# A change to a kernel

A Trainium2 kernel in Tile. Each change is traced through the code before it is run; then its result is given, and at the end why.

## The inputs

From the reference program:

~~~python
D_MODEL = 1024
BATCH = 1
SEQ = 1024
DEPTH = 1
DEC_BATCH = 8
DEC_SEQ = 1
PAST_LEN = 2048
PAGE_SIZE = 128
HEAD_DIM = 64
HEADS_PER_GROUP = 4
DIL_GROUPS = ((128, 1), (512, 4), (2048, 16))
N_ATTN_HEADS = HEADS_PER_GROUP * len(DIL_GROUPS)
QKV_W = N_ATTN_HEADS * HEAD_DIM
ATTN_OUT = HEADS_PER_GROUP * HEAD_DIM
Q_BLOCK = 128
NUM_BUCKETS = 32
MAX_DISTANCE = 2048
D_INNER = 2 * D_MODEL
SSD_HEAD_DIM = 64
SSD_HEADS = D_INNER // SSD_HEAD_DIM
SSD_GROUPS = 8
D_STATE = 128
D_CONV = 4
CONV_DIM = D_INNER + 2 * SSD_GROUPS * D_STATE
SSD_CHUNK = 128
D_FF = 4 * D_MODEL
EPS = 1e-6
N_IN = 3 * QKV_W + D_INNER + CONV_DIM + SSD_HEADS + 2 * D_MODEL
kernel_name = 'hybrid_dilated_attn_ssd_decoder_step'
~~~

The reference program's inputs, by name, type and shape:

~~~text
x_prompt: float32 [1, 1024, 1024]
x_sample: float32 [8, 1, 1024]
cache_kv_g0: float32 [1, 8, 128, 2, 4, 64]
cache_kv_g1: float32 [1, 8, 512, 2, 4, 64]
cache_kv_g2: float32 [1, 8, 2048, 2, 4, 64]
state_ssm: float32 [1, 8, 32, 64, 128]
state_conv: float32 [1, 8, 3, 4096]
c_prompt: float32 [1, 1024]
c_sample: float32 [8, 1024]
rel_bias: float32 [32, 12]
w_ada: float32 [1, 1024, 6144]
b_ada: float32 [1, 6144]
norm1_g: float32 [1, 1024]
norm2_g: float32 [1, 1024]
w_in: float32 [1, 1024, 10528]
conv_w: float32 [1, 4, 4096]
conv_b: float32 [1, 4096]
dt_bias: float32 [1, 32]
a_log: float32 [1, 32]
d_skip: float32 [1, 32]
ssd_norm_g: float32 [1, 2048]
w_o_attn: float32 [1, 256, 1024]
w_o_ssd: float32 [1, 2048, 1024]
w_out: float32 [1, 1024, 1024]
w_up: float32 [1, 1024, 4096]
w_down: float32 [1, 4096, 1024]
final_g: float32 [1024]
~~~

## The kernel

This version passes the check below. Parts that the changes do not touch are left out, as marked.

~~~python
import math
from contextlib import ExitStack
import concourse.bass as bass
import concourse.tile as tile
from concourse import mybir
F32 = mybir.dt.float32
F32R = mybir.dt.float32r
I32 = mybir.dt.int32
AF = mybir.ActivationFunctionType
OP = mybir.AluOpType
AX = mybir.AxisListType
PSUM = bass.MemoryType.PSUM
DRAM = bass.MemoryType.DRAM
D = 1024
S = 1024
NB = 8
NT = S + NB
CH = [(0, 384), (384, 384), (768, 264)]
GROUPS = [(128, 1), (512, 4), (2048, 16)]
EPS = 1e-6
CKB = (19, 10)
Q_C, K_C, V_C, Z_C, X_C, B_C, C_C, DT_C, GA_C, GS_C = (
    0, 768, 1536, 2304, 4352, 6400, 7424, 8448, 8480, 9504)
R_BADA, R_N1, R_N2, R_CB, R_SG = 0, 48, 56, 64, 96
def dap(src, offset, ap):
    return bass.AP(tensor=src.tensor, offset=src.offset + offset, ap=ap)
def trunk(tc, I, O):
    nc = tc.nc
    ctx = ExitStack()
    with ctx:
        _trunk(ctx, tc, nc, I, O)
def _trunk(ctx, tc, nc, I, O):
    V, A, P, T = nc.vector, nc.scalar, nc.gpsimd, nc.tensor
    dma = nc.sync.dma_start
    ctx.enter_context(tc.manual_schedule(engines={mybir.EngineType.PE}))
    consts = ctx.enter_context(tc.tile_pool(name="consts", bufs=1))
    dram = ctx.enter_context(tc.tile_pool(name="dram", bufs=1, space=DRAM))
    psum = ctx.enter_context(tc.tile_pool(name="psum", bufs=1, space=PSUM))
    wp = ctx.enter_context(tc.tile_pool(name="wp", bufs=1))
    hp_ = ctx.enter_context(tc.tile_pool(name="hp", bufs=1))
    def ps_mm():
        return psum.tile([128, 512], F32, name="mm", tag="mm", bufs=3)
    def ps_():
        return psum.tile([128, 512], F32, name="ps", tag="ps", bufs=5)
    def h_tiles(halo=0):
        return tuple([[hp_.tile([128, nt + (halo if ci else 0)], F32R, name=p, tag=f"{p}{ci}", bufs=8)
                       for ci, (_, nt) in enumerate(CH)] for _ in range(8)] for p in ('hh', 'hl'))
    def chs(t):
        return [t[:, t0:t0 + nt] for t0, nt in CH]
# ... lines 50 to 54 left out
    def load_raw(src, r0, kt, c0, n, pool=None, bufs=None):
        if not pool:
            raws.append(raws.pop(0))
            pool, bufs = raws[-1]
        raw = pool.tile([128, 512], F32, name="wraw", tag="wraw", bufs=bufs)
        raw = raw[:, :kt * n].rearrange("p (a b) -> p a b", a=kt)
        cols = src.shape[1]
        lastw[0] = dma(raw, dap(src, r0 * cols + c0, [[cols, 128], [128 * cols, kt], [1, n]]))
        return raw
    def load_w(src, r0, kt, c0, n, side=False, into=None, raw=None):
# ... lines 65 to 68 left out
        elif side:
            hi = wp.tile([128, 256], F32R, name="shi", tag="shi", bufs=2)
            lo = wp.tile([128, 256], F32R, name="slo", tag="slo", bufs=2)
        else:
            hi = wp.tile([128, 512], F32R, name="whi", tag="whi", bufs=4)
            lo = wp.tile([128, 512], F32R, name="wlo", tag="wlo", bufs=4)
        hi, lo = (x[:, :kt * n].rearrange("p (a b) -> p a b", a=kt) for x in (hi, lo))
        A.copy(hi, raw)
        P.tensor_tensor(lo, raw, hi, op=OP.subtract)
        return hi, lo
    class Dense:
        def __init__(self, src, r0, c0, n, x, evac, pre=None, halo=0):
            self.a = (src, r0, c0, n, x, evac, pre)
            self.halo = halo
            self.units = self.raw = None
        def fetch(self, kt=4):
            if self.raw is None:
                src, r0, c0, n, x, *_ = self.a
                nk = self.nk = len(x[0]) if isinstance(x, tuple) else 8
                self.kt = kt
                self.raw = [load_raw(src, r0 + 128 * k, min(kt, nk - k), c0, n) for k in range(0, nk, kt)]
        def load(self, into=None, kt=4):
            if self.units is None:
                self.fetch(kt)
                src, r0, c0, n, *_ = self.a
                self.units = [None] * self.nk
                for i, raw in enumerate(self.raw):
                    k = i * self.kt
                    u = min(self.kt, self.nk - k)
                    hi, lo = load_w(src, 0, u, c0, n, into=into[i] if into else None, raw=raw)
                    self.units[k:k + u] = [(hi[:, i, :], lo[:, i, :]) for i in range(u)]
# ... lines 100 to 124 left out
    def rest(n):
        t = clock[0] + n
        while clock[0] < t:
            yield 'wait'
    def pump(n):
        done = 0
        while n > 0:
            for g in list(sides):
                r = next(g, 'end')
                if r == 'end':
                    sides.remove(g)
                if r != 'wait':
                    break
            else:
                return done
            n -= 1
            done += 1
        return done
    def drain():
        while sides:
            clock[0] += 1
            pump(2)
    nxt = []
    def run(jobs, pace=0.0, after=None, ahead=1):
        credit = 0.0
        jobs = list(jobs)
        for i, job in enumerate(jobs):
            job.load()
# ... lines 153 to 163 left out
                pump(k)
    cst = consts.tile([128, 257], F32, name="cst")
    dma(cst, I['c_masks'])
    ident, tri, ones = cst[:, :128], cst[:, 128:256], cst[:, 256:]
    vecT = consts.tile([128, 112], F32, name="vecT")
    cwT = consts.tile([128, 4, 32], F32, name="cwT")
    mod = consts.tile([128, 48, 9], F32, name="mod")
    cT = consts.tile([128, 8, 9], F32, name="cT")
    A1 = consts.tile([128, 8, 9], F32, name="A1")
    dtk = consts.tile([128, 9, 32], F32, name="dtk")
    acs = consts.tile([128, 8, 32], F32, name="acs")
    dcy = consts.tile([128, 8, 32], F32, name="dcy")
    cdk = consts.tile([128, 8, 32], F32, name="cdk")
    dsel = consts.tile([128, 16, 17], F32, name="dsel")
    att_d = dram.tile([3, 2, NT, 132], F32, name="att_d")
    xT_d = dram.tile([8, 128, NT], F32, name="xT_d")
    rep1_d = dram.tile([12, 384], F32, name="rep1_d")
    rep_d = dram.tile([12, 128, 384], F32, name="rep_d")
    qkv_d = dram.tile([3, 8, 768], F32, name="qkv_d")
    bc_d = dram.tile([8, 2, 8, 128], F32, name="bc_d")
    ac_d = dram.tile([2, 32, 1024], F32, name="ac_d")
    HALO = 4
    hx_ = h_tiles(HALO)
    hh, hl = hx_
    h_ = tuple([[t[:, HALO if ci else 0:] for ci, t in enumerate(r)] for r in x] for x in hx_)
    def rsqrt_cols(y, v, t):
        V.tensor_scalar(y.bitcast(I32), v.bitcast(I32), -0.5, 1597463007.0, op0=OP.mult, op1=OP.add)
        for _ in range(3):
            V.tensor_tensor(t, v, y, op=OP.mult)
            V.scalar_tensor_tensor(t, t, -0.5, y, op0=OP.mult, op1=OP.mult)
            V.scalar_tensor_tensor(y, t, 1.5, y, op0=OP.add, op1=OP.mult)
    class Mod:
        def __init__(self, q, pool, bufs):
            self.q, self.pool, self.bufs = q, pool, bufs
            self.r = {}
        def raw(self, k):
            if k < 8:
                r = self.r[k] = self.pool.tile([128, 2048], F32, name="wada", tag="wada", bufs=self.bufs)
                lastw[0] = dma(r, dap(w_ada, 128 * k * 6 * D + 2048 * self.q, [[6 * D, 128], [1, 2048]]))
        def steps(self, slow=False):
# ... lines 204 to 220 left out
            m = self.pool.tile([128, 512], F32, name="m4", tag="m4", bufs=1)
# ... lines 222 to 226 left out
            for i in range(4):
                T.transpose(pt[:, i * 128:(i + 1) * 128], m[:, i * 128:(i + 1) * 128], ident)
            f0 = 16 * self.q
            V.tensor_tensor(mod[:, f0:f0 + 16, :].rearrange("p (j i) c -> p j i c", i=4),
                            pt.rearrange("p (i j c) -> p j i c", i=4, j=4)[:, :, :, :9],
                            vecT[:, R_BADA + f0:R_BADA + f0 + 16].rearrange("p (j i) -> p j i", i=4)[:, :, :, None]
                            .to_broadcast([128, 4, 4, 9]), op=OP.add)
            yield
    def rstd_cols(sq, scale, eps, pool):
        ps = ps_()
        for i in range(3):
            T.matmul(ps[:, i:i + 1], sq[:, i * 128:(i + 1) * 128], ones, start=True, stop=True)
        r = pool.tile([128, 3, 3], F32, name="rstd", tag="rstd", bufs=2)
        V.tensor_scalar(r[:, 1], ps[:, :3], scale, eps, op0=OP.mult, op1=OP.add)
        rsqrt_cols(r[:, 0], r[:, 1], r[:, 2])
        return r[:, 0]
    qk_cm = [tc.tile_pool(name="qka", bufs=1), tc.tile_pool(name="qkb", bufs=1, side="right")]
    qk = [qk_cm[0].__enter__(), None]
    dr_cm = tc.tile_pool(name="dr", bufs=1)
    dr = dr_cm.__enter__()
    dtraw = dr.tile([32, NT], F32, name="dtraw")
    def dt_evac(ci, t0, nt, ps):
        V.tensor_copy(dtraw[:, t0:t0 + nt], ps[:32, :nt])
    dj = Dense(w_in, 0, DT_C, 32, h_, dt_evac)
    p0_cm = tc.tile_pool(name="p0", bufs=1)
    p0 = p0_cm.__enter__()
    px_cm = tc.tile_pool(name="px", bufs=1)
    px = px_cm.__enter__()
    WADA = 4
    def xt_tile():
        return px.tile([128, 1024], F32, name="xt", tag="xt", bufs=5)
    def xT_tile(dt=F32):
        return px.tile([128, 768 if dt == F32 else 1024], dt, name="xT", tag="xT", bufs=4)
# ... lines 260 to 263 left out
    def load_x(ci):
        for j in range(3 * ci, 3 * ci + 3):
            x = xt_tile()
            if j < 8:
                dma(x, I['x_prompt'][0, j * 128:(j + 1) * 128, :])
            else:
                dma(x[:8], I['x_sample'].rearrange("b o d -> (b o) d"))
            xt.append(x)
# ... lines 272 to 280 left out
    ss = p0.tile([128, 9], F32, name="ss")
    V.memset(ss, 1.0)
    rs = p0.tile([128, 2, 9], F32, name="rs")
    load_x(0)
    next(mod0)
    th = xt_tile()[:9]
    A.activation(th, c9, AF.Tanh, scale=0.5)
    V.scalar_tensor_tensor(c9, th, 1.0, c9, op0=OP.add, op1=OP.mult)
    ps = ps_()
    for k in range(8):
        T.transpose(ps[:, k * 9:k * 9 + 9], c9[:, k * 128:(k + 1) * 128], ident[:9, :9])
    A.mul(cT, ps[:, :72].rearrange("p (k c) -> p k c", c=9), 0.5)
    ps = ps_()
    T.transpose(ps[:, :112], v1, ident[:112, :112])
    T.transpose(ps[:, 128:256], v2, ident)
    V.tensor_copy(vecT, ps[:, :112])
    A.mul(cwT, ps[:, 128:256].rearrange("p (k f) -> p k f", k=4), 0.5)
    A.mul(vecT[:, R_CB:R_CB + 32], vecT[:, R_CB:R_CB + 32], 0.5)
    xn = {}
    def make_x(ci):
# ... lines 301 to 306 left out
        c3 = slice(3 * ci, 3 * ci + 3)
        V.tensor_scalar(ss[:, c3], ss[:, c3], 1.0 / D, EPS, op0=OP.mult, op1=OP.add)
        rsqrt_cols(rs[:, 0, c3], ss[:, c3], rs[:, 1, c3])
        st = {}
        for k in range(8):
# ... lines 312 to 314 left out
            for i, j in enumerate(js):
                n = 128 if j < 8 else 8
                T.transpose(ps[:, i * 128:i * 128 + n], xt[j][:n, k * 128:(k + 1) * 128], ident[:n, :n])
            A.copy(st[k][:, k % 2, :nt], ps[:, :nt])
        yield
        rb = ps_()
        for i, j in enumerate(js):
            T.transpose(rb[:, i * 128:(i + 1) * 128], rs[:, 0, j:j + 1].to_broadcast([128, 128]), ident)
        if ci == 2:
            last = (p0.tile([128, 2048], F32, name="wada", tag="wada", bufs=WADA),
                    p0.tile([128, 512], F32, name="m4", tag="m4", bufs=1))
        for k in range(8):
            if ci < 2:
                x = p0.tile([128, nt], F32, name="xn", tag=f"xn{ci}", bufs=8)
# ... lines 329 to 336 left out
    def make_h(ci):
        t0, nt = CH[ci]
        n = min(S, t0 + nt) - t0
        for k in range(8):
            x = xn[k, ci]
            if k % 2:
                A.activation(x[:, :n], x[:, :n], AF.Identity, bias=mod[:, k, 0:1], scale=A1[:, k, 0:1])
            else:
                V.tensor_scalar(x[:, :n], x[:, :n], A1[:, k, 0:1], mod[:, k, 0:1], op0=OP.mult, op1=OP.add)
# ... lines 346 to 357 left out
    for _ in range(7):
        next(mod0)
    ckp = None
    def ck(n=384, count=0, dt=F32):
        k = int(n <= 264)
        live[k] += count
        return ckp.tile([128, (384, 264)[k]], dt, name="ck", tag=f"ck{k}", bufs=CKB[k])
    def abig():
        return at.tile([128, NT], F32, name="big", tag="big", bufs=12)
    def bias_side():
        relb = dp.tile([33, 12], F32, name="relb")
# ... lines 369 to 371 left out
        for g in range(3):
            ohs.append(dp.tile([33, 384], F32, name="oh", tag="oh", bufs=3))
            dma(ohs[g], I['c_onehot'][:, g, :])
        yield from rest(2)
        for g in range(3):
            ps = ps_()
            T.matmul(ps[:4, :384], relb[:, 4 * g:4 * g + 4], ohs[g], start=True, stop=True)
            st = dp.tile([4, 384], F32, name="rep", tag="oh2", bufs=1)
            V.tensor_copy(st, ps[:4, :384])
# ... lines 381 to 384 left out
    def attn_jobs(u, tiles):
# ... lines 386 to 388 left out
        for w, c in enumerate((Q_C, K_C, V_C)):
            def pre():
                while u > 1 and ats[u - 2] in sides:
                    clock[0] += 1
                    pump(2)
                tiles.append(qk[u % 2].tile([128, NT], F32, name="big", tag="big", bufs=3))
# ... lines 395 to 415 left out
    def attn_side(u, tiles):
# ... lines 417 to 423 left out
        bias = at.tile([128, 2, 256], F32, name="bias", tag="bias", bufs=2)
# ... lines 425 to 437 left out
        def tok(j):
            kout = j == 7 if g == 0 else (j % 2 == 1 if g == 1 else True)
            kv = vtok[j] = at.tile([128, 2, 128], F32, name="kv", tag="kv", bufs=5)
            ps = ps_()
# ... lines 442 to 455 left out
        def scores(j):
            nk = 128 * len(kbs[j])
            b0 = 128 if (g < 2 and nk == 128) else 0
            st = sts[j] = at.tile([128, 2, 256], F32, name="st", tag="st", bufs=4)
            o = os_[j] = at.tile([128, 132], F32, name="o", tag="o", bufs=4)
            lm = o[:, 128:132]
            nm = at.tile([128, 2], F32, name="nm", tag="nm", bufs=2)
# ... lines 463 to 474 left out
        def turn(j):
            ps = ps_()
            n = len(kbs[j])
            for kb in range(n):
                for hb in range(2):
                    i = 2 * kb + hb
                    T.transpose(ps[:, i * 128:(i + 1) * 128], sts[j][:, hb, kb * 128:(kb + 1) * 128], ident)
            pt = pts[j] = at.tile([128, 4, 128], F32, name="pt", tag="pt", bufs=2)
            (A.copy if j % 2 else V.tensor_copy)(pt.rearrange("p a b -> p (a b)")[:, :256 * n], ps[:, :256 * n])
# ... lines 484 to 503 left out
        for j in range(11):
# ... lines 505 to 508 left out
            if j == 0:
                row = at.tile([8, 3, 128], F32, name="row", tag="row", bufs=1)
# ... lines 511 to 524 left out
    def decode_attn(g):
# ... lines 526 to 531 left out
        row = dc.tile([8, 3, 256], F32, name="row", tag="row", bufs=1)
        dma(row.rearrange("p k c -> p (k c)"), qkv_d[g])
        bd = dc.tile([8, 4, 129], F32, name="bd", tag="bd", bufs=1)
        dma(bd, dap(rep_d, g * 4 * 128 * 384 + 127, [[384, 8], [128 * 384, 4], [1, 129]]))
        sc = dc.tile([128, 4, 8], F32, name="sc", tag="sc", bufs=1)
        for b in range(8):
            qb = dc.tile([128, 256], F32, name="qb", tag="qb", bufs=2)
            dma(qb, dap(qkv_d, (g * 8 + b) * 768, [[0, 128], [1, 256]]))
            kc = dc.tile([128, 256], F32, name="kc", tag="kc", bufs=4)
# ... lines 541 to 546 left out
        sm = dc.tile([8, 4, 129], F32, name="sm", tag="sm", bufs=1)
        so_ = dc.tile([8, 2, 132], F32, name="so_", tag="so_", bufs=1)
        tm = dc.tile([8, 4, 64], F32, name="tm", tag="tm", bufs=1)
        tv = tm.rearrange("p h d -> p (h d)")
        sn = dc.tile([8, 8], F32, name="sn", tag="sn", bufs=1)
        ps = ps_()
# ... lines 553 to 558 left out
        mx = dc.tile([8, 4], F32, name="mx8", tag="mx8", bufs=1)
        V.tensor_reduce(mx, sm, axis=AX.X, op=OP.max)
# ... lines 561 to 566 left out
        ps = ps_()
        for h in range(4):
            T.transpose(ps[:, h * 8:(h + 1) * 8], sm[:, h, :128], ident[:8, :8])
        pd = dc.tile([128, 8, 4], F32, name="pd", tag="pd", bufs=1)
# ... lines 571 to 573 left out
        def fetch(b):
            vcs[b] = dc.tile([128, 256], F32, name="vc", tag="kc", bufs=4)
            dma(vcs[b], dap(cache, b * off * 512 + 256, [[dil * 512, 128], [1, 256]]))
# ... lines 577 to 589 left out
        su = [dc.tile([128, 256], F32, name="su", tag="kc", bufs=4) for _ in range(2)]
        for i in range(2):
            (A.copy if i else V.tensor_copy)(su[i], pu[:, 256 * i:256 * i + 256])
        u8 = dc.tile([8, 4, 64], F32, name="u8", tag="u8", bufs=1)
# ... lines 594 to 602 left out
    def dt_side(dp):
        raw = dtraw
        sel = dp.tile([32, 144], F32, name="sel")
        dma(sel, I['c_sel'])
        bdt = dp.tile([128, 2, 32], F32, name="bdt")
        dma(bdt[:, 0, :], dap(I['dt_bias'], 0, [[0, 128], [1, 32]]))
        dma(bdt[:, 1, :], dap(I['a_log'], 0, [[0, 128], [1, 32]]))
        r17 = dp.tile([32, 17], F32, name="r17")
        dma(r17[:, 16:17], dap(I['d_skip'], 0, [[1, 32], [1, 1]]))
        A.activation(bdt[:, 1, :], bdt[:, 1, :], AF.Exp)
        ps = ps_()
# ... lines 614 to 616 left out
        x = dp.tile([128, 9, 32], F32, name="x")
# ... lines 618 to 621 left out
        u = dp.tile([128, 9, 32], F32, name="u")
        t = dp.tile([128, 9, 32], F32, name="t")
        t2 = dp.tile([128, 9, 32], F32, name="t2")
        p = dp.tile([128, 9, 32], F32, name="p")
        V.scalar_tensor_tensor(u, x, -1.0, x, op0=OP.mult, op1=OP.min)
        A.activation(u, u, AF.Exp)
        V.tensor_scalar(t, u, 2.0, None, op0=OP.add)
        V.reciprocal(t, t)
        V.tensor_tensor(t, t, u, op=OP.mult)
        V.tensor_tensor(t2, t, t, op=OP.mult)
# ... lines 632 to 634 left out
        V.scalar_tensor_tensor(p, p, 1.0, t, op0=OP.add, op1=OP.mult)
        V.tensor_scalar(x, x, 0.0, None, op0=OP.max)
        V.scalar_tensor_tensor(dtk, p, 2.0, x, op0=OP.mult, op1=OP.add)
# ... lines 638 to 652 left out
        es = dp.tile([8, 32], F32, name="es")
        A.activation(es, a[:8, 8, :], AF.Exp)
        yield from rest(1)
        for i in range(2):
            ar = dp.tile([32, 2, 512], F32, name="ar", tag="ar", bufs=1)
# ... lines 658 to 663 left out
        ps = ps_()
# ... lines 665 to 667 left out
        r16 = dp.tile([32, 16, 17], F32, name="r16")
# ... lines 669 to 671 left out
        ps = ps_()
        T.matmul(ps[:, :272], sel[:, :128], r16.rearrange("p i c -> p (i c)"), start=True, stop=True)
        V.tensor_copy(dsel, ps[:, :272].rearrange("p (i c) -> p i c", c=17))
        yield
    ws = I['state_ssm']
    wso = O['ssm_sample']
    cpr = O['conv_prompt'].rearrange("l b k c -> (l b k) c")
    sd = None
    sacc = []
    def acc_tiles():
        return [accp.tile([128, NT], F32, name="acc", tag="acc", bufs=8) for _ in range(8)]
    def z_jobs(gi, tl):
        jobs = []
        for t in range(2):
            tl['z'].append([None] * 3)
            def evac(ci, t0, nt, ps, t=t):
                dst = tl['z'][t][ci] = ck(nt, 1)
                th = sa.tile([128, 384], F32, name="th", tag="th", bufs=2)
                A.activation(th[:, :nt], ps[:, :nt], AF.Tanh, scale=0.5)
                V.scalar_tensor_tensor(dst[:, :nt], th[:, :nt], 1.0, ps[:, :nt], op0=OP.add, op1=OP.mult)
                tl['nz'] += 1
            jobs.append(Dense(w_in, 0, Z_C + gi * 256 + t * 128, 128, h_, evac))
        return jobs
    def x_jobs(gi, tl):
        chans = [gi * 256, gi * 256 + 128, 2048 + gi * 128, 3072 + gi * 128]
        st = {}
        def fin():
            pt = ps_()
            for i in range(4):
                T.transpose(pt[:11, i * 128:(i + 1) * 128], st['last'][:, i, :], ident)
            for p, parts in enumerate((((chans[0], 0, 256),), ((chans[2], 0, 128), (chans[3], 128, 128)))):
                t = sa.tile([11, 256], F32, name="tail", tag="tail", bufs=2)
                A.copy(t, pt[:11, p * 256:(p + 1) * 256])
                for lo, o, n in parts:
                    dma(cpr[:, lo:lo + n], t[0:3, o:o + n])
                    dma(dap(O['conv_sample'], 2 * 4096 + lo, [[3 * 4096, 8], [1, n]]), t[3:11, o:o + n])
        tl['fin'] = fin
        jobs = []
        for i, ch in enumerate(chans):
            f = ch // 128
            tl['x'].append([None] * 3)
            def evac(ci, t0, nt, ps, i=i, f=f):
# ... lines 714 to 717 left out
                acc = ck(nt, 1)
                A.activation(acc[:, :n], ps[:, x0:x0 + n], AF.Identity, bias=bias, scale=w[3])
                for k in range(3):
                    d = 3 - k
# ... lines 722 to 724 left out
                if nt > n:
                    V.scalar_tensor_tensor(acc[:, n:nt], ps[:, x0 + n:x0 + nt], w[3], cvs[:, f, :],
                                           op0=OP.mult, op1=OP.add)
                    if i == 0:
                        st['last'] = sa.tile([128, 4, 11], F32, name="last", tag="last", bufs=2)
                    A.copy(st['last'][:, i, :], ps[:, x0 + n - 3:x0 + nt])
                th = sa.tile([128, 384], F32, name="th", tag="th", bufs=2)
# ... lines 732 to 738 left out
    def ssd_sides(gi, tl):
        X, Z = tl['x'], tl['z']
        hs = slice(4 * gi, 4 * gi + 4)
        def at_(i, c):
            return X[i][c // 3][:, (c % 3) * 128:(c % 3) * 128 + 128]
        sam = slice(256, 264)
        def decode():
# ... lines 746 to 750 left out
            rb = sa.tile([11, 256], F32, name="rb", tag="tail", bufs=2)[:8].rearrange("p (k n) -> p k n", k=2)
            ps = ps_()
            T.transpose(ps[:8, 0:128], X[2][2][:, sam], ident)
            T.transpose(ps[:8, 128:256], X[3][2][:, sam], ident)
            V.tensor_copy(rb.rearrange("p k n -> p (k n)"), ps[:8, :256])
            dma(bc_d[gi].rearrange("k b n -> b k n"), rb)
            got = {}
            def load(bh):
                if bh > 3:
                    return
                bc = sd.tile([128, 2, 2, 128], F32, name="bc", tag="bc", bufs=2)
                dma(bc, dap(bc_d, gi * 2048 + bh * 256, [[0, 128], [1024, 2], [128, 2], [1, 128]]))
                hs_ = []
                for t in range(2):
                    r0 = bh * 2 * 262144 + (4 * gi + 2 * t) * 8192
                    hst = sd.tile([128, 2, 128], F32, name="hst", tag="hst", bufs=3)
                    dma(hst, dap(ws, r0, [[128, 128], [262144, 2], [1, 128]]))
                    hs_.append((r0, hst))
                got[bh] = bc, hs_
            load(0)
            yield from rest(2)
            for bh in range(4):
                load(bh + 1)
                bc, hs_ = got[bh]
                for t, (r0, hst) in enumerate(hs_):
                    ds = dsel[:, 2 * gi + t, :]
                    dx = sd.tile([128, 8], F32, name="dx", tag="dx", bufs=2)
                    xcol = X[t][2][:, 256 + 2 * bh:258 + 2 * bh]
                    V.tensor_tensor(dx[:, :2], xcol, ds[:, 2 * bh:2 * bh + 2], op=OP.mult)
                    for i in range(2):
                        tmp = sd.tile([128, 128], F32, name="tmp", tag="tmp", bufs=3)
# ... lines 782 to 790 left out
        A_, S_ = {}, {}
        D_ = {}
        def load(c):
            if c > 7:
                return
            ar = D_[c] = sd.tile([128, 4, 128], F32, name="ar", tag="ar", bufs=3)
            dma(ar, dap(ac_d, 4 * gi * 1024 + c * 128, [[0, 128], [1024, 4], [1, 128]]))
        def prep(c):
            ar = D_.pop(c)
            er = None
            if c:
                er = sd.tile([128, 2, 128], F32, name="er", tag="er", bufs=2)
# ... lines 803 to 805 left out
            pt = ps_()
            T.transpose(pt[:, 0:128], at_(0, c), ident)
            T.transpose(pt[:, 128:256], at_(1, c), ident)
            T.transpose(pt[:, 256:384], at_(2, c), ident)
            T.matmul(pt[:, 384:512], at_(2, c), at_(3, c), start=True, stop=True)
            xd = sd.tile([128, 4, 64], F32, name="xd", tag="xd", bufs=2)
            xw = sd.tile([128, 4, 64], F32, name="xw", tag="xw", bufs=2)
            bt = sd.tile([128, 128], F32, name="bt", tag="bt", bufs=2)
            cb = sd.tile([128, 128], F32, name="cb", tag="cb", bufs=1)
            V.tensor_tensor(xd, pt[:, :256].rearrange("p (h d) -> p h d", h=4),
                            dtk[:, c, hs, None].to_broadcast([128, 4, 64]), op=OP.mult)
            A.copy(bt, pt[:, 256:384])
            V.tensor_tensor(xw, pt[:, :256].rearrange("p (h d) -> p h d", h=4),
                            dcy[:, c, hs, None].to_broadcast([128, 4, 64]), op=OP.mult)
            V.tensor_tensor(cb, pt[:, 384:512], tri, op=OP.mult)
            for h in range(4):
                A.activation(ar[:, h, :], ar[:, h, :], AF.Relu, bias=acs[:, c, 4 * gi + h:4 * gi + h + 1],
                             scale=-1.0)
            A.activation(ar, ar, AF.Exp, scale=-1.0)
            P.tensor_tensor(ar, ar, cb[:, None, :].to_broadcast([128, 4, 128]), op=OP.mult)
            A_[c] = (ar, er, xd, xw, bt)
        def state(c):
            ar, er, xd, xw, bt = A_[c]
            pst = ps_()
            T.matmul(pst[:, :256], bt, xw.rearrange("p h d -> p (h d)"), start=True, stop=True)
            st = S_[c] = sd.tile([128, 256], F32, name="state", tag="state", bufs=3)
            if c:
                P.tensor_tensor(st.rearrange("p (h d) -> p h d", h=4),
                                S_[c - 1].rearrange("p (h d) -> p h d", h=4),
                                cdk[:, c, hs, None].to_broadcast([128, 4, 64]), op=OP.mult)
                V.tensor_tensor(st, pst[:, :256], st, op=OP.add)
            else:
                A.copy(st, pst[:, :256])
        def out(c):
            ar, er, xd, xw, bt = A_[c]
            py = ps_()
            if c:
                for t in range(2):
                    T.matmul(py[:, 256 + t * 128:384 + t * 128], S_[c - 1][:, t * 128:(t + 1) * 128],
                             at_(3, c), start=True, stop=True)
            for t in range(2):
                for hb in range(2):
                    T.matmul(py[hb * 64:(hb + 1) * 64, t * 128:(t + 1) * 128], xd[:, 2 * t + hb, :],
                             ar[:, 2 * t + hb, :], start=True, stop=True)
            if c:
                t1 = er.rearrange("p t l -> p (t l)")
                V.tensor_tensor(t1, py[:, 256:512], t1, op=OP.mult)
                V.tensor_tensor(t1, py[:, :256], t1, op=OP.add)
            for t in range(2):
                V.scalar_tensor_tensor(at_(t, c), at_(t, c), dsel[:, 2 * gi + t, 16:17],
                                       er[:, t, :] if c else py[:, t * 128:(t + 1) * 128],
                                       op0=OP.mult, op1=OP.add)
        sq_, rs_, hi_, lo_ = {}, {}, {}, {}
        def sums(ci):
            nt = CH[ci][1]
            sq = sq_[ci] = [sd.tile([128, 384], F32, name="sq", tag="sq", bufs=2) for _ in range(2)]
            for t in range(2):
                P.tensor_tensor(X[t][ci][:, :nt], X[t][ci][:, :nt], Z[t][ci][:, :nt], op=OP.mult)
                A.activation(sq[t][:, :nt], X[t][ci][:, :nt], AF.Square)
            V.tensor_tensor(sq[0][:, :nt], sq[0][:, :nt], sq[1][:, :nt], op=OP.add)
            if nt < 384:
                V.memset(sq[0][:, nt:], 0.0)
        def rstd(ci):
            rs_[ci] = rstd_cols(sq_[ci][0], 1.0 / 256, 4 * EPS, sd)
        def norm(ci):
            nt = CH[ci][1]
            ps = ps_()
            for i in range(3):
                T.transpose(ps[:, i * 128:(i + 1) * 128], rs_[ci][:, i:i + 1].to_broadcast([128, 128]), ident)
            for t in range(2):
                y = X[t][ci][:, :nt]
                V.scalar_tensor_tensor(y, y, vecT[:, R_SG + 2 * gi + t:R_SG + 2 * gi + t + 1],
                                       ps[:, :nt], op0=OP.mult, op1=OP.mult)
                hi_[t, ci] = ck(nt, dt=F32R)[:, :nt]
                lo_[t, ci] = ck(nt, dt=F32R)[:, :nt]
                A.copy(hi_[t, ci], y)
                P.tensor_tensor(lo_[t, ci], y, hi_[t, ci], op=OP.subtract)
        def project():
            w = {}
            def fetch(f):
                if f < 8:
                    w[f] = load_w(w_os, gi * 256, 2, f * 128, 128, side=True)
            fetch(0)
            yield from rest(1)
# ... lines 890 to 906 left out
        def chunks():
# ... lines 908 to 931 left out
            for t in range(2):
                T.transpose(ps[:, t * 128:(t + 1) * 128], S_[7][:, t * 128:(t + 1) * 128], ident)
            fin = sd.tile([128, 2, 128], F32, name="fin", tag="er", bufs=2)
            A.copy(fin, ps[:, :256].rearrange("p (t n) -> p t n", t=2))
            dma(dap(O['ssm_prompt'], 4 * gi * 8192, [[128, 128], [16384, 2], [1, 128]]), fin)
            yield
        def finish_():
            for ci in range(3):
                while tl['c'] < min(8, 3 * ci + 3) or tl['nz'] < 6 or (ci == 2 and not tl['dec']):
                    yield 'wait'
                yield from rest(1)
                sums(ci)
                yield from rest(2)
                rstd(ci)
                yield from rest(2)
                norm(ci)
                yield
            yield from project()
        return [finish_(), chunks(), decode()]
    def finish(gens):
        idle = 0
        while any(g in sides for g in gens):
            clock[0] += 1
            idle = 0 if pump(2) else idle + 1
            assert idle < 50
# ... lines 957 to 963 left out
    wt = [p0.tile([128, 2048], F32R, name="wada", tag="wada", bufs=WADA) for _ in range(2)]
    next(mod0)
    V.scalar_tensor_tensor(A1, mod[:, 8:16, :], 1.0, vecT[:, R_N1:R_N1 + 8, None].to_broadcast([128, 8, 9]),
                           op0=OP.add, op1=OP.mult)
    make_h(0)
# ... lines 969 to 973 left out
    def first_(i):
        next(gens[i])
        clock[0] += 1
# ... lines 977 to 994 left out
    at_cm = tc.tile_pool(name="at", bufs=1, side="right")
    at = at_cm.__enter__()
    dc_cm = tc.tile_pool(name="dc", bufs=1, side="right")
    dc = dc_cm.__enter__()
    qk[1] = qk_cm[1].__enter__()
    dp_cm = tc.tile_pool(name="dt", bufs=1)
    dp = dp_cm.__enter__()
    dts = dt_side(dp)
    mods = (x for q in (1, 2) for x in Mod(q, dp, 2).steps(True))
    sides.extend([dts, bias_side(), mods])
    ats = [attn_side(u, atl[u]) for u in range(6)]
# ... lines 1006 to 1013 left out
    ck_cm = tc.tile_pool(name="ck", bufs=1)
    ckp = ck_cm.__enter__()
    sa_cm = tc.tile_pool(name="sa", bufs=1)
    sa = sa_cm.__enter__()
    cvs = sa.tile([128, 32, 8], F32, name="cvs")
    def conv_side():
# ... lines 1020 to 1027 left out
        for f0 in (0, 16):
            ps = ps_()
            for i in range(16):
                f = f0 + i
                T.transpose(ps[:, i * 24:(i + 1) * 24], cs[f // 3][:24, (f % 3) * 128:(f % 3) * 128 + 128],
                            ident[:24, :24])
            pv = ps[:, :384].rearrange("p (i b k) -> p i k b", i=16, k=3)
            fs = slice(f0, f0 + 16)
            c, t = (sa.tile([128, 384], F32, name="th", tag="th", bufs=2)[:, :128]
                    .rearrange("p (i b) -> p i b", i=16) for _ in range(2))
            for k in range(3):
                V.tensor_tensor(t if k else c, pv[:, :, k, :], cwT[:, k, fs, None].to_broadcast([128, 16, 8]),
                                op=OP.mult)
                if k:
                    V.tensor_tensor(c, c, t, op=OP.add)
            V.tensor_tensor(cvs[:, fs], c, vecT[:, R_CB + f0:R_CB + f0 + 16, None].to_broadcast([128, 16, 8]),
                            op=OP.add)
            yield
# ... lines 1046 to 1053 left out
    sd_cm = tc.tile_pool(name="sd", bufs=1)
    sd = sd_cm.__enter__()
    accp = ctx.enter_context(tc.tile_pool(name="accp", bufs=1, side="right"))
    sacc.extend(acc_tiles())
# ... lines 1058 to 1067 left out
    def ga_job(f):
        def ev(ci, t0, nt, ps):
            t = tas[f, ci] = ck(nt, 1)
            A.activation(t[:, :nt], ps[:, :nt], AF.Tanh, scale=0.5)
        return Dense(w_in, 0, GA_C + f * 128, 128, h_, ev)
    def gs_job(f):
        def ev(ci, t0, nt, ps):
            t = ck(nt)
            A.activation(t[:, :nt], ps[:, :nt], AF.Tanh, scale=0.5)
            s = sacc[f][:, t0:t0 + nt]
            V.scalar_tensor_tensor(s, t[:, :nt], 1.0, s, op0=OP.add, op1=OP.mult)
        return Dense(w_in, 0, GS_C + f * 128, 128, h_, ev)
# ... lines 1080 to 1085 left out
    mg_cm = tc.tile_pool(name="mg", bufs=1)
    mg = mg_cm.__enter__()
    A2 = A1
    V.tensor_scalar(A2, mod[:, 32:40, :], 1.0, None, op0=OP.add)
    V.tensor_tensor(A2, A2, vecT[:, R_N2:R_N2 + 8, None].to_broadcast([128, 8, 9]), op=OP.mult)
    V.tensor_scalar(mod[:, 16:24, :], mod[:, 16:24, :], 0.5, None, op0=OP.mult)
    ath = [mg.tile([128, NT], F32R, name=f"ath{t}") for t in range(2)]
    atlo = [mg.tile([128, NT], F32R, name=f"atl{t}") for t in range(2)]
    at2 = tuple([chs(t) for t in x] for x in (ath, atlo))
    def merge():
        ms = {}
        def load(j):
            n = 128 if j < 8 else 8
            m = ms[j] = mg.tile([128, 3, 2, 132], F32, name="m", tag="m", bufs=3)
            dma(m[:n].rearrange("p g t c -> p (g t) c"),
                dap(att_d, j * 128 * 132, [[132, n], [NT * 132, 6], [1, 132]]))
        def weigh(j):
            n = 128 if j < 8 else 8
            m = ms[j]
            mx = mg.tile([128, 2, 2], F32, name="mx", tag="mx", bufs=2)
            e = mg.tile([128, 3, 2, 2], F32, name="e", tag="e", bufs=2)
            w = mg.tile([128, 3, 2, 2], F32, name="w", tag="w", bufs=2)
            V.tensor_tensor(mx[:n], m[:n, 0, :, 130:132], m[:n, 1, :, 130:132], op=OP.max)
            V.tensor_tensor(mx[:n], mx[:n], m[:n, 2, :, 130:132], op=OP.max)
            V.tensor_tensor(e[:n], m[:n, :, :, 130:132], mx[:n, None].to_broadcast([n, 3, 2, 2]), op=OP.subtract)
            A.activation(e[:n], e[:n], AF.Exp)
            V.tensor_tensor(w[:n], e[:n], m[:n, :, :, 128:130], op=OP.mult)
            V.tensor_tensor(mx[:n], w[:n, 0], w[:n, 1], op=OP.add)
            V.tensor_tensor(mx[:n], mx[:n], w[:n, 2], op=OP.add)
            V.reciprocal(mx[:n], mx[:n])
            V.tensor_tensor(e[:n], e[:n], mx[:n, None].to_broadcast([n, 3, 2, 2]), op=OP.mult)
            for g in range(3):
                uv = m[:n, g, :, :128].rearrange("p t (h d) -> p t h d", h=2)
                P.tensor_tensor(uv, uv, e[:n, g, :, :, None].to_broadcast([n, 2, 2, 64]), op=OP.mult)
            V.tensor_tensor(m[:n, 0, :, :128], m[:n, 0, :, :128], m[:n, 1, :, :128], op=OP.add)
            V.tensor_tensor(m[:n, 0, :, :128], m[:n, 0, :, :128], m[:n, 2, :, :128], op=OP.add)
        def turn(j):
            n = 128 if j < 8 else 8
            m = ms[j]
            ps = ps_()
            for t in range(2):
                T.transpose(ps[:, t * 128:t * 128 + n], m[:n, 0, t, :128], ident[:n, :n])
            for t in range(2):
                sl = slice(j * 128, j * 128 + n)
                A.copy(ath[t][:, sl], ps[:, t * 128:t * 128 + n])
                V.tensor_tensor(atlo[t][:, sl], ps[:, t * 128:t * 128 + n], ath[t][:, sl], op=OP.subtract)
# ... lines 1132 to 1139 left out
    def oa_job(f):
        def ev(ci, t0, nt, ps):
            t = tas[f, ci][:, :nt]
            s = sacc[f][:, t0:t0 + nt]
            V.scalar_tensor_tensor(t, t, 1.0, ps[:, :nt], op0=OP.add, op1=OP.mult)
            P.tensor_tensor(s, s, t, op=OP.add)
            A.copy(g_[0][f][ci], s)
            V.tensor_tensor(g_[1][f][ci], s, g_[0][f][ci], op=OP.subtract)
            if ci == 2:
                oa_done.append(f)
        return Dense(w_oa, 0, f * 128, 128, at2, ev)
    def add_gated(x, t0, nt, ps, gate):
        n = min(S, t0 + nt) - t0
        V.scalar_tensor_tensor(x[:, t0:t0 + n], ps[:, :n], gate[:, 0:1], x[:, t0:t0 + n],
                               op0=OP.mult, op1=OP.add)
        if nt > n:
            tm = consts.tile([128, 8], F32, name="gtmp", tag="gtmp", bufs=2)
            V.tensor_tensor(tm, ps[:, n:nt], gate[:, 1:9], op=OP.mult)
            V.tensor_tensor(x[:, S:], x[:, S:], tm, op=OP.add)
    def wo_job(f):
        def ev(ci, t0, nt, ps):
            add_gated(x1[f], t0, nt, ps, mod[:, 16 + f, :])
            sl = slice(t0, t0 + nt)
            if f == 0:
                A.activation(ssq[ci][:, :nt], x1[f][:, sl], AF.Square)
            else:
                sq = ck(nt)
                A.activation(sq[:, :nt], x1[f][:, sl], AF.Square)
                V.tensor_tensor(ssq[ci][:, :nt], ssq[ci][:, :nt], sq[:, :nt], op=OP.add)
            wo_n[ci] += 1
        return Dense(w_out, 0, f * 128, 128, lambda: g_, ev)
    def xT_side():
        for f in range(8):
            while len(oa_done) <= f:
                yield 'wait'
            yield from rest(1)
            dma(x1[f], xT_d[f])
            yield
    sides.append(merge())
    oa = [oa_job(f) for f in range(8)]
    mgs = list(sides)[-1]
    run(gs, pace=3.0)
    finish([mgs])
# ... lines 1183 to 1189 left out
    n2_cm = tc.tile_pool(name="n2", bufs=1, side="right")
    n2 = n2_cm.__enter__()
    ssq = [n2.tile([128, 384], F32, name=f"ssq{i}") for i in range(3)]
    wo_n = [0, 0, 0]
    def norm2(ci):
# ... lines 1195 to 1199 left out
        if nt < 384:
            V.memset(ssq[ci][:, nt:], 0.0)
        yield from rest(1)
        r = rstd_cols(ssq[ci], 1.0 / D, EPS, n2)
        yield from rest(1)
        ps = ps_()
        for i in range(3):
            T.transpose(ps[:, i * 128:(i + 1) * 128], r[:, i:i + 1].to_broadcast([128, 128]), ident)
        for f in range(8):
            t = n2.tile([128, 384], F32, name="ht", tag="ht", bufs=3)
            V.tensor_tensor(t[:, :nt], x1[f][:, sl], ps[:, :nt], op=OP.mult)
            A.activation(t[:, :n], t[:, :n], AF.Identity, bias=mod[:, 24 + f, 0:1], scale=A2[:, f, 0:1])
            if nt > n:
                V.tensor_tensor(t[:, n:nt], t[:, n:nt], A2[:, f, 1:9], op=OP.mult)
# ... lines 1214 to 1217 left out
    def run_by_chunk(jobs, pace, after=()):
        gens = [j.steps() for j in jobs]
        after = list(after)
        for ci in range(3):
            for i, g in enumerate(gens):
                next(g)
                if ci and after:
                    after.pop(0).load()
                clock[0] += 1
                pump(pace)
    def up_job(f, x, i):
        def ev(ci, t0, nt, ps):
            dh, dl = x[0][i], x[1][i]
            sl = slice(t0, t0 + nt)
            r = ml.tile([128, 384], F32, name="r", tag="r", bufs=3)
            A.activation(r[:, :nt], ps[:, :nt], AF.Relu)
            V.tensor_tensor(r[:, :nt], r[:, :nt], r[:, :nt], op=OP.mult)
            A.copy(dh[:, sl], r[:, :nt])
            V.tensor_tensor(dl[:, sl], r[:, :nt], dh[:, sl], op=OP.subtract)
        return Dense(w_up, 0, f * 128, 128, lambda: u_, ev)
# ... lines 1238 to 1256 left out
    ml_cm = tc.tile_pool(name="ml", bufs=1)
# ... lines 1258 to 1274 left out
    def down_job(blk, f, x):
        def ev(ci, t0, nt, ps):
            add_gated(x1[f], t0, nt, ps, mod[:, 40 + f, :])
        return Dense(w_dn, blk * 512, f * 128, 128, x, ev)
    for blk in range(8):
        x = xs[blk]
        for i, n in enumerate(("dh", "dl")):
            x[i].extend(ml.tile([128, NT], F32R, name=n, tag=n, bufs=6) for _ in range(4))
# ... lines 1283 to 1291 left out
    with tc.tile_pool(name="fn", bufs=1) as fn:
        fgb = ml.tile([128, NT], F32R, name="dh", tag="dh", bufs=6).bitcast(F32)[:, :1024]
        jk = ml.tile([128, NT], F32R, name="dl", tag="dl", bufs=6).bitcast(F32)
# ... lines 1295 to 1297 left out
        def out_rows(j):
            n = 128 if j < 8 else 8
            return n, slice(j * 128, j * 128 + n)
        def turn(j, f0, f1, ps=None, c0=0):
            n, sl = out_rows(j)
            if j not in rows:
                rows[j] = fn.tile([128, 1024], F32, name="xo", tag="xo", bufs=3)
            if ps is None:
                ps = ps_()
            for k in range(f0, f1):
                T.transpose(ps[:n, c0 + (k - f0) * 128:c0 + (k - f0 + 1) * 128], x1[k][:, sl], ident)
            def evac(acc):
                w = (f1 - f0) * 128
                A.activation(jk[:n, :w], ps[:n, c0:c0 + w], AF.Square, accum_out=acc[:n])
                V.tensor_tensor(rows[j][:n, f0 * 128:f1 * 128], ps[:n, c0:c0 + w],
                                fgb[:n, f0 * 128:f1 * 128], op=OP.mult)
            return evac
        def put(j, r):
            n, sl = out_rows(j)
            o = O['y_prompt'][0, sl, :] if j < 8 else O['y_sample'].rearrange("b o d -> (b o) d")
            if j == 7:
                A.mul(rows[j][:n], rows[j][:n], r[:n])
            else:
                V.tensor_scalar(rows[j][:n], rows[j][:n], r[:n], None, op0=OP.mult)
            dma(o, rows[j][:n])
        def final(ci):
            s2 = fn.tile([128, 6, 3], F32, name="s2", tag="s2", bufs=2)
# ... lines 1325 to 1342 left out
            if ci == 2:
                V.tensor_tensor(s2[:, 3], s2[:, 3], s2[:, 2], op=OP.add)
            V.tensor_scalar(s2[:, 3], s2[:, 3], 1.0 / D, EPS, op0=OP.mult, op1=OP.add)
            rsqrt_cols(s2[:, 4], s2[:, 3], s2[:, 5])
            for i, j in enumerate(js):
# ... lines 1348 to 1357 left out
        for ci in range(3):
# ... lines 1359 to 1366 left out
def shape_consts():
    import numpy as np
    masks = np.ones((128, 257), np.float32)
    i = np.arange(128)
    masks[:, :128] = np.eye(128)
    masks[:, 128:256] = i[:, None] <= i[None, :]
    onehot = np.zeros((33, 3, 384), np.float32)
    for g, (_, dil) in enumerate(GROUPS):
# ... lines 1375 to 1392 left out
_INS = ['x_prompt', 'x_sample', 'cache_kv_g0', 'cache_kv_g1', 'cache_kv_g2', 'state_ssm', 'state_conv',
# ... lines 1394 to 1396 left out
_OUTS = {
# ... lines 1398 to 1405 left out
def kernel(**inputs):
# ... lines 1407 to 1412 left out
    I = {n: nc.dram_tensor(n, a.shape, mybir.dt.from_np(a.dtype), kind="ExternalInput").ap()
         for n, a in arrays.items()}
    O = {n: nc.dram_tensor(n, s, F32, kind="ExternalOutput").ap() for n, s in _OUTS.items()}
# ... lines 1416 to 1420 left out
~~~

## The check

Each version is built for the chip and then run in the instruction-level simulator with its race detector on. The run must end, and the outputs must be finite and agree with the reference within bounds. A version can fail by a data race, a semaphore race, a deadlock, NaN or inf, wrong values, a read of memory that it has not written, or a refusal by the build. The simulator fills memory that was never written with NaN and refuses most reads of bytes that still belong to an earlier tile. Tile gives a tile its slot at its first write; tiles of one tag take their slots in the order in which the code first writes them, while other ready work may be reordered; a deadlock over slots is found when the kernel is built. The race detector takes semaphore waits and drains, with what follows from them, as order. Queue order serves between TensorE's matmuls and transposes, except in the row-tile case below; on another engine it does not order a compute instruction's write after an earlier compute instruction's read, whatever the distance. It also counts as data races, when nothing orders them, two engines on one PSUM bank and 32-partition quadrant, reads included; two matmuls from different row tiles of one tiling mode into one bank and quadrant; and two Pool instructions in which different Q7 cores both read or both write the same 16 partitions, the cores being counted from each operand's start partition. A wait on an engine's compute instruction covers its earlier compute instructions. Most reads of SBUF or PSUM bytes last written under another tensor's name are refused, padding included.

## Change 1, to the kernel above

~~~diff
--- before.py
+++ after.py
@@ -164,6 +164,8 @@
                 pump(k)
     cst = consts.tile([128, 257], F32, name="cst")
     dma(cst, I['c_masks'])
+    mhalf = consts.tile([128, 1], F32, name="mhalf")
+    V.memset(mhalf, -0.5)
     ident, tri, ones = cst[:, :128], cst[:, 128:256], cst[:, 256:]
     vecT = consts.tile([128, 112], F32, name="vecT")
     cwT = consts.tile([128, 4, 32], F32, name="cwT")
@@ -187,11 +189,10 @@
     hh, hl = hx_
     h_ = tuple([[t[:, HALO if ci else 0:] for ci, t in enumerate(r)] for r in x] for x in hx_)
     def rsqrt_cols(y, v, t):
-        V.tensor_scalar(y.bitcast(I32), v.bitcast(I32), -0.5, 1597463007.0, op0=OP.mult, op1=OP.add)
-        for _ in range(3):
-            V.tensor_tensor(t, v, y, op=OP.mult)
-            V.scalar_tensor_tensor(t, t, -0.5, y, op0=OP.mult, op1=OP.mult)
-            V.scalar_tensor_tensor(y, t, 1.5, y, op0=OP.add, op1=OP.mult)
+        P.tensor_tensor(y, v, mhalf[:y.shape[0]].to_broadcast(list(y.shape)), op=OP.pow)
+        V.tensor_tensor(t, v, y, op=OP.mult)
+        V.scalar_tensor_tensor(t, t, -0.5, y, op0=OP.mult, op1=OP.mult)
+        V.scalar_tensor_tensor(y, t, 1.5, y, op0=OP.add, op1=OP.mult)
     class Mod:
         def __init__(self, q, pool, bufs):
             self.q, self.pool, self.bufs = q, pool, bufs
@@ -232,14 +233,22 @@
                             vecT[:, R_BADA + f0:R_BADA + f0 + 16].rearrange("p (j i) -> p j i", i=4)[:, :, :, None]
                             .to_broadcast([128, 4, 4, 9]), op=OP.add)
             yield
-    def rstd_cols(sq, scale, eps, pool):
+    def rstd_rows(sq, scale, eps, t):
         ps = ps_()
         for i in range(3):
-            T.matmul(ps[:, i:i + 1], sq[:, i * 128:(i + 1) * 128], ones, start=True, stop=True)
-        r = pool.tile([128, 3, 3], F32, name="rstd", tag="rstd", bufs=2)
-        V.tensor_scalar(r[:, 1], ps[:, :3], scale, eps, op0=OP.mult, op1=OP.add)
+            T.matmul(ps[32 * i:32 * i + 32, :128], ones.to_broadcast([128, 32]), sq[:, i * 128:(i + 1) * 128],
+                     start=True, stop=True)
+        r = t[:96, :384].rearrange("p (k c) -> p k c", k=3)
+        V.tensor_scalar(r[:, 1], ps[:96, :128], scale, eps, op0=OP.mult, op1=OP.add)
         rsqrt_cols(r[:, 0], r[:, 1], r[:, 2])
         return r[:, 0]
+    def spread_rows(r):
+        ps = ps_()
+        for i in range(3):
+            T.matmul(ps[:, i * 128:(i + 1) * 128],
+                     ident[32 * i:32 * i + 32, 32 * i:32 * i + 1].to_broadcast([32, 128]),
+                     r[32 * i:32 * i + 32], start=True, stop=True)
+        return ps
     qk_cm = [tc.tile_pool(name="qka", bufs=1), tc.tile_pool(name="qkb", bufs=1, side="right")]
     qk = [qk_cm[0].__enter__(), None]
     dr_cm = tc.tile_pool(name="dr", bufs=1)
@@ -866,12 +875,10 @@
             if nt < 384:
                 V.memset(sq[0][:, nt:], 0.0)
         def rstd(ci):
-            rs_[ci] = rstd_cols(sq_[ci][0], 1.0 / 256, 4 * EPS, sd)
+            rs_[ci] = rstd_rows(sq_[ci][0], 1.0 / 256, 4 * EPS, sq_[ci][1])
         def norm(ci):
             nt = CH[ci][1]
-            ps = ps_()
-            for i in range(3):
-                T.transpose(ps[:, i * 128:(i + 1) * 128], rs_[ci][:, i:i + 1].to_broadcast([128, 128]), ident)
+            ps = spread_rows(rs_[ci])
             for t in range(2):
                 y = X[t][ci][:, :nt]
                 V.scalar_tensor_tensor(y, y, vecT[:, R_SG + 2 * gi + t:R_SG + 2 * gi + t + 1],
@@ -1200,11 +1207,9 @@
         if nt < 384:
             V.memset(ssq[ci][:, nt:], 0.0)
         yield from rest(1)
-        r = rstd_cols(ssq[ci], 1.0 / D, EPS, n2)
+        r = rstd_rows(ssq[ci], 1.0 / D, EPS, n2.tile([128, 384], F32, name="rstd", tag="ht", bufs=3))
         yield from rest(1)
-        ps = ps_()
-        for i in range(3):
-            T.transpose(ps[:, i * 128:(i + 1) * 128], r[:, i:i + 1].to_broadcast([128, 128]), ident)
+        ps = spread_rows(r)
         for f in range(8):
             t = n2.tile([128, 384], F32, name="ht", tag="ht", bufs=3)
             V.tensor_tensor(t[:, :nt], x1[f][:, sl], ps[:, :nt], op=OP.mult)
~~~

### Trace

1. Hunks in order.
- Hunk 1: new `consts` tile `mhalf` [128, 1], set by `V.memset(mhalf, -0.5)`.
- Hunk 2: `rsqrt_cols` replaces the integer seed and three Newton rounds by a GpSimd `OP.pow` and one round. Callers: `make_x`, `final`, `rstd_rows`.
- Hunk 3: `rstd_cols` becomes `rstd_rows`, with matmuls into partitions 0-95 of a `ps` tile and scratch in a passed tile `t`. New `spread_rows` issues three K=32 matmuls into one `ps` tile.
- Hunk 4: SSD `rstd` uses `sq_[ci][1]` (tag `sq`, bufs=2) as scratch; `norm` calls `spread_rows`.
- Hunk 5: `norm2` takes scratch from tag `ht` (bufs=3) and calls `spread_rows`.

2. `mhalf`. Is it written before it is read? The memset stands right after the `cst` load, under the name `mhalf`, and covers all 128 partitions. The first read is the `pow` in `make_x`, traced later, so Tile draws the V-to-Pool wait. Growth is 4 bytes per partition plus padding, and tag `rstd` leaves `sd` and `n2`, so no space sum is formed.

3. The `pow` operands. In `make_x`, `y = rs[:, 0, c3]` and `v = ss[:, c3]` are [128, 3] in SBUF. In `final` they are `s2[:, 4]` and `s2[:, 3]`, [128, 3] in SBUF. In `rstd_rows` they are `r[:, 0]` and `r[:, 1]`, [96, 128] in SBUF. No operand is in PSUM, because `V.tensor_scalar(r[:, 1], ps[:96, :128], ...)` evacuates first. `mhalf[:96].to_broadcast([96, 128])` matches the shape. Whether GpSimd `tensor_tensor` accepts `OP.pow`, the Trainium skill does not say; this is an open risk of refusal and no finding.

4. Pool neighbours. Can different Q7 cores meet on the same 16 partitions? All three `pow` operands start at partition 0, so core k takes partitions 16k to 16k+15 in each. The printed neighbours, `P.tensor_tensor(lo, raw, hi, ...)` and the `sums` multiply, also start at partition 0 and touch other tiles. Two `pow` calls both read `mhalf` from partition 0, with the same core on the same partitions, which closes the question.

5. Values of `rsqrt_cols`. With y = v^-0.5: t = v·y, then t = (-0.5·t)·y = -0.5·v·y², then y = (t + 1.5)·y. That is one correct Newton round. The removed lines were all on VectorE and on the same three slices; the new V reads of `y` depend on the Pool write through Tile. `v` is a sum of squares times a positive scale plus `EPS` or `4 * EPS`, so it is positive; the columns zeroed by `V.memset(sq[0][:, nt:], 0.0)` give v = eps and a finite result.

6. `rstd_rows` matmuls. lhsT is `ones.to_broadcast([128, 32])`, K=128, M=32; rhs is `sq[:, i*128:(i+1)*128]`, N=128.
- i=0 writes partitions 0-31, columns 0-127, the sums for tokens 0-127.
- i=1 writes partitions 32-63, tokens 128-255.
- i=2 writes partitions 64-95, tokens 256-383.
All inputs start at partition 0, so these share one row tile and differ in column tile. Each writes its own quadrant, and `start=True` clears bits only there. The read `ps[:96, :128]` is exactly the written region.

7. Scratch in the SSD path. `t[:96, :384]` splits into three [96, 128] slices. `sums` reads `sq[1][:, :nt]` in its add and then has no further use for it. `r[:, 1]` (columns 128-255) is written by `tensor_scalar`, `r[:, 0]` by `pow`, `r[:, 2]` by the first V multiply, each before its read. For ci=2, nt=264, columns 264-383 of `sq[1]` are unwritten by `sums`, yet `r[:, 2]` writes columns 256-383 on partitions 0-95 before reading them. Slots: both `sq` slots are held until `spread_rows` reads `sq[1]`. `finish_` runs `norm(ci)` before `sums(ci+1)`, so the release does not wait on a later `sq` tile.

8. Scratch in `norm2`. The `rstd` tile takes one `ht` slot. Its last reader is the third matmul of `spread_rows`, which needs only a `ps` slot. The eight `ht` tiles f=0 to f=7 follow and read `ps`. The tile that needs the scratch slot waits for those matmuls, which depend on no later `ht` tile, so no cycle forms within one call. Part of `norm2` and its scheduling across chunks are left out and are not judged.

9. `spread_rows` values. lhsT is `ident[32i:32i+32, 32i:32i+1]` broadcast to [32, 128]: row 0 is all ones and rows 1-31 are zero. rhs is `r[32i:32i+32]`, [32, 128], fully written and finite. out[m, n] = r[32i, n] for all 128 m, the factor of token 128i+n, the same as the old transpose gave.

10. `spread_rows` placement. `ps_()` returns one [128, 512] fp32 tile, 2048 bytes per partition, one bank.
- i=0: inputs on partitions 0-31, row tile 0, output partitions 0-127, bytes 0-511.
- i=1: inputs on partitions 32-63, row tile 32, partitions 0-127, bytes 512-1023.
- i=2: inputs on partitions 64-95, row tile 64, partitions 0-127, bytes 1024-1535.
The Trainium skill, page "TensorE: Matmul & The Clock Gate", states that the row position comes from the start partition of lhsT and rhs, and that K=32 matmuls in distinct row groups run concurrently. All three have K=32, M=128, one tiling mode, and write all four quadrants of the same bank.

11. Does anything order them? The loop body holds only `T.matmul`. The outputs are disjoint columns and the inputs are only read, so no data dependency lies between i=0, 1 and 2. Waits for `r` or the `ps` slot are waits on other engines, not on the preceding matmul. Tile gives two TensorE instructions queue order only, and the check does not accept queue order across row tiles. The Trainium skill, page "PSUM — Partial Sum Buffer", states that different row tiles may not use one bank at once, that software must synchronise them, and that guarding goes by bank and quadrant, not by address, so disjoint columns do not help. The removed transposes each took 128 partitions from partition 0 and formed no row tiles. The pair i=0, i=1 is an unordered bank conflict.

12. Weighing. The conflict in `spread_rows` exists on every schedule and is first met at `norm(0)` of SSD group gi=0, again in every later `norm` and `norm2`. A build refusal of `OP.pow` or of the broadcast operands would come earlier but is not shown by any printed line. Values, written bytes and slots close in steps 5 to 9. The expected first failure is a data race on the PSUM bank between matmuls of row tiles 0 and 32.

Verdict before the run: it fails with a data race (chance of passing: 7 in 100).

### Result

The version failed with a data race.

~~~text
PsumBankConflict: PSUM bank conflict (core 0): PE WRITE(ps_5912) and the earlier PE WRITE(ps_5912) both use PSUM bank 7, partitions 0-31, and nothing orders them: the earlier instruction is PE instruction #2812 and engine PE is only synchronized with PE instructions through #2750. PSUM collision: two Tensor Engine matmuls from different row tiles (stationary operands at SBUF partitions 0 and 32, tiling mode 32x128) write the same PSUM bank quadrant (partitions 0-127 and 0-127) without ordering. The PE array runs different row tiles of one tiling mode concurrently; on trn2 this is NRT error 1004 (PSUM_COLLISION) at 4 or more fp32 columns per matmul and silently wrong sums at 1-2 columns.
Prior Instruction I-5913 :  PE Matmult wait:S[DVE_49]>=642 out=[dt.float32@ps_5912_set:[[512, 128], [1, 128]]] in=[dt.float32@sq_5578_set:[[384, 32], [1, 128]], dt.float32@cst_71_set:[[257, 32], [0, 128]]] start_tensor_calc=True stop_tensor_calc=True tile_size=(32, 128) tile_position=(0, 0) 
Current Instruction I-5914 :  PE Matmult out=[dt.float32@ps_5912_set+128:[[512, 128], [1, 128]]] in=[dt.float32@sq_5578_set+12288:[[384, 32], [1, 128]], dt.float32@cst_71_set+8256:[[257, 32], [0, 128]]] start_tensor_calc=True stop_tensor_calc=True tile_size=(32, 128) tile_position=(32, 0) 
~~~

## Trying a fix

Step 11 found this fault: I-5913 and I-5914 are the i=0 and i=1 matmuls of `spread_rows`, at tile positions (0, 0) and (32, 0), both writing `ps_5912` in bank 7, and PE #2812 is not covered by the synchronization through #2750.

~~~diff
--- before.py
+++ after.py
@@ -247,6 +247,6 @@
         for i in range(3):
             T.matmul(ps[:, i * 128:(i + 1) * 128],
-                     ident[32 * i:32 * i + 32, 32 * i:32 * i + 1].to_broadcast([32, 128]),
-                     r[32 * i:32 * i + 32], start=True, stop=True)
+                     ident[:96, 32 * i:32 * i + 1].to_broadcast([96, 128]),
+                     r, start=True, stop=True)
         return ps
     qk_cm = [tc.tile_pool(name="qka", bufs=1), tc.tile_pool(name="qkb", bufs=1, side="right")]
~~~

Each matmul now has K=96 from partition 0, so all three leave the 32-row tiling and queue order serves. Column 32i of `ident` has its single one in row 32i, so out[m, n] is still r[32i, n]. All 96 rows of `r` are written and finite, so the zeros bring no NaN. No tile or bank is added. The main risk is a later fault, in `norm2` or `final`, that the first one hid. Chance of passing: 88 in 100.

The patched version passed the check.

The run confirms that the K=96 matmuls in `spread_rows` share no bank across row tiles, and that both callers, `norm` and `norm2`, give values within bounds; the patched version was not run on a chip. The patch cures the fault by taking away the different row tiles and adds no wait. It gives up the K=32 row placement alone: `rstd_rows`, the scratch tiles and the `OP.pow` seed stay.

## Why change 1 failed

The deciding rule stands in the message and in the Trainium skill, page "PSUM — Partial Sum Buffer": matmuls from different row tiles of one tiling mode must not write one bank and quadrant unordered, even at disjoint columns. A chip would fail as well: that page reports error 1004 at 4 or more fp32 columns, and these matmuls write 128. Before the change, 128-partition transposes from partition 0 kept these writes in one row tile.

The trace in hindsight. Steps 10 and 11 decided it. One remark in step 7 is false but harmless: the slot of `sq[0]` is free once the matmuls of `rstd_rows` have read it, and only the slot of `sq[1]` is held until `spread_rows`.

The `sq` operand confirms the SSD `norm` path of step 12; group gi=0 and chunk 0 are likely but not named. The doubt of step 3 is settled for the build and simulator: the patched version keeps `OP.pow` on GpSimd and passed; on a chip, not run. The values, scratch and slots of steps 5 to 9 held in a finished run, step 9 with the wider K=96 operands. Step 4 named only two of the printed Pool neighbours, and step 8 left part of `norm2` unjudged; the run showed no fault in either. No second fault was hidden behind the first.

To carry over. When a change adds matmuls whose operands cover only some of the rows (32 here) and start at different partitions, so that they fall in different row tiles of one tiling mode, check which PSUM bank and quadrants each one writes. Disjoint columns of one bank do not help, and queue order does not order different row tiles.
